# A change to a kernel

A Trainium2 kernel in raw Bass. Each change is traced through the code before it is run; then its result is given, and at the end why.

## The inputs

From the reference program:

~~~python
D_MODEL = 1024
BATCH = 1
SEQ = 512
DEPTH = 1
HEAD_DIM = 64
N_SB_HEADS = 8
N_FOX_HEADS = 8
SB_WIDTH = N_SB_HEADS * HEAD_DIM
FOX_WIDTH = N_FOX_HEADS * HEAD_DIM
MIX_WIDTH = SB_WIDTH + FOX_WIDTH
IN_WIDTH = 3 * SB_WIDTH + 3 * FOX_WIDTH + N_FOX_HEADS
D_FF = 2816
BLOCK_Q = 128
N_MOD = 9
EPS = 1e-6
CHUNK = 64
N_META = 16
Q_BLOCK = 128
GLA_HEADS = 4
GLA_DK = 64
GLA_DV = 128
GLA_GATE_RANK = 16
GLA_TAU = 16.0
GLA_QK = GLA_HEADS * GLA_DK
GLA_VW = GLA_HEADS * GLA_DV
MLA_HEADS = 4
MLA_Q_RANK = 256
MLA_KV_RANK = 128
MLA_NOPE = 128
MLA_ROPE = 64
MLA_V = 128
MLA_OUT = MLA_HEADS * MLA_V
ROPE_BASE = 10000.0
D_MIX = GLA_VW + MLA_OUT
IN_WIDTHS = (GLA_QK, GLA_QK, GLA_VW, GLA_VW, GLA_GATE_RANK, MLA_Q_RANK, MLA_KV_RANK, MLA_ROPE)
D_IN = sum(IN_WIDTHS)
N_GROUPS = 8
EXPERTS_PER_GROUP = 8
N_EXPERTS = N_GROUPS * EXPERTS_PER_GROUP
TOP_K = 2
D_EXPERT = 512
MOE_BLOCK = 128
_drawn_inputs = setup_inputs
def setup_inputs(seed=0):
    out = dict(first_inputs(seed))
    for name, value in second_inputs(seed + 1).items():
        if name != "x":
            out[name + "_2"] = value
    return out
def setup_inputs(seed=0):
    import zlib
    import numpy as np
    out = dict(_drawn_inputs(seed))
    spreads = {}
    factors = {'g_ffn1': 4.005,
     'g_mix': 2.908,
     'g_q': 6.484,
     'g_k': 7.056,
     'g_ffn2': 4.01,
     'mix_norm_2': 3.181,
     'gla_b_a_2': 2.67,
     'gla_out_norm_2': 4.666,
     'mla_q_norm_2': 8.0,
     'mla_kv_norm_2': 8.0,
     'ffn_norm_2': 2.772,
     'router_group_b_2': 6.252,
     'router_expert_b_2': 21.369,
     'final_norm_2': 7.98}
    for name, (base, spread) in spreads.items():
        noise = np.random.default_rng([zlib.crc32(name.encode()), seed]).standard_normal(out[name].shape)
        drawn = base * np.exp(spread * noise) if base else spread * noise
        out[name] = jnp.asarray(drawn.astype(out[name].dtype))
    for name, factor in factors.items():
        out[name] = (out[name] * factor).astype(out[name].dtype)
    return out
~~~

## The kernel

This version passes the check below. Parts that the changes do not touch are left out, as marked.

~~~python
from contextlib import ExitStack
import numpy as np
import concourse.bass as bass
from concourse import mybir
ALU = mybir.AluOpType
ACT = mybir.ActivationFunctionType
F32 = mybir.dt.float32
I32 = mybir.dt.int32
U32 = mybir.dt.uint32
AX_X = mybir.AxisListType.X
P = 128
D = 1024
KC = D // P
SEQ = 512
META = 16
TOK = SEQ + META
# ... lines 17 to 19 left out
HD = 64
N_SLOT = 6
SLOT = 4096
TILE_AT = [0, 128, 384, 768]
# ... lines 24 to 27 left out
COLS = {}
def _cols():
    at = 0
# ... lines 31 to 38 left out
LOG_EXP = "natural_log_exp_and_others"
GH = 4
CHUNK = 64
# ... lines 42 to 46 left out
NG, NE = 8, 64
DE = 512
CAP = 32
QUAD = 4
N_ASG = 2 * SEQ
MAX_BLOCKS = NE + (N_ASG - NE) // CAP
MAX_QUADS = (MAX_BLOCKS + QUAD - 1) // QUAD
NT = SEQ // P
CONST = {}
def constant_tables():
# ... lines 57 to 75 left out
    rows = np.zeros((P, TOK), np.float32)
    rows[:] = np.concatenate([np.cos(angle)] * 4, axis=0)
    parts.append(("rope_cos", rows))
    rows = np.zeros((P, TOK), np.float32)
# ... lines 80 to 86 left out
    at = 0
# ... lines 88 to 97 left out
        before = (self.filled[s], self.freed[s])
# ... lines 99 to 101 left out
def build(nc, a, out):
    ctx = ExitStack()
    with ctx:
        def sb(name, shape, dt=F32):
            return ctx.enter_context(nc.sbuf_tensor(name, shape, dt))
        def sem(name):
            return ctx.enter_context(nc.semaphore(name))
# ... lines 109 to 122 left out
        ps = ctx.enter_context(nc.psum_tensor("ps", [P, 8, 512], F32))
        def const(name):
            at, n = CONST[name]
            return cst[:, at:at + n]
        def col(name, j=None):
            at, n = COLS[name]
            return cols[:, at:at + n] if j is None else cols[:, at + j:at + j + 1]
        ident, ones = const("ident"), const("ones")
        c_act = small[:, 0:8]
        c_exp = small[:, 8:16]
        scale = [small[:, 16 + 8 * r:24 + 8 * r] for r in range(3)]
        gate = [small[:, 40 + 8 * r:48 + 8 * r] for r in range(3)]
        eps_col = sb("eps_col", [P, 1])
# ... lines 136 to 155 left out
        Z_AT = [(0, 0), (0, P), (1, 0), (2, 0)]
# ... lines 157 to 253 left out
        glst = sb("glst", [P, 64])
# ... lines 255 to 257 left out
        h2 = part(0, 4096).rearrange("p (t d) -> p t d", t=NT)
        u2 = part(4096, 4096).rearrange("p (t d) -> p t d", t=NT)
        turned = [part(9216 + D * j, D).rearrange("p (k t) -> p k t", k=KC) for j in range(2)]
        picked_rows = [part(10240 + 256 * j, 256) for j in range(2)]
        gain_row = part(8192, D)
# ... lines 263 to 265 left out
        rb = hT[:, :, :].rearrange("p k t -> p (k t)")
        expert_ix = sb("expert_ix", [1, P], I32)
        pairs_ix = sb("pairs_ix", [1, 4], I32)
        mo = xT[:, :, :].rearrange("p k t -> p (k t)")
        xsT = mo[:, 0:1024].rearrange("p (k s) -> p k s", k=KC)
        ys = mo[:, 1024:2048]
        mo2 = hT[:, :, :].rearrange("p k t -> p (k t)")
        sg = [part(9216 + 512 * j, 512)[0:CAP] for j in range(2)]
        hrow = [mo2[0:CAP, 2432 + 512 * j:2944 + 512 * j] for j in range(2)]
        hid = [mo2[:, 3456 + P * j:3456 + P * (j + 1)].rearrange("p (c s) -> p c s", c=4) for j in range(2)]
        gate_rows = mo2[:, 3712:4224].rearrange("p (t m) -> p t m", t=NT)
# ... lines 277 to 285 stand in the diff
            for m in shape:
                n *= m
            ap = rb[:, at[0]:at[0] + n]
            at[0] += n
            if len(shape) == 1:
                return ap
            names = "abcd"[:len(shape)]
            return ap.rearrange("p (" + " ".join(names) + ") -> p " + " ".join(names),
                                **{c: m for c, m in zip(names[1:], shape[1:])})
        lg = scratch(NT, 72)
        t8, ghot, hot1, hot2, el, hots = (scratch(NT, 8) for _ in range(6))
# ... lines 297 to 310 left out
        assert at[0] <= 2432
        sq_row = part(9216 + 512, D)
# ... lines 313 to 365 left out
        s_my = sem("expert_down_done")
        s_eg = sem("expert_sigmoid_ready")
        s_hd = sem("expert_hidden_ready")
        s_ha = sem("expert_hidden_rows_ready")
        s_ta = sem("expert_hidden_turned")
        s_yc = sem("expert_rows_ready")
        s_oh = sem("quad_rows_hot_ready")
        s_gh = sem("quad_gates_hot_ready")
        s_gt = sem("quad_gates_turned")
        s_gtc = sem("quad_gates_copied")
        s_cmb = sem("combined_on_tensor")
        s_sum = sem("combined_added")
# ... lines 378 to 386 left out
        UNITS = [(3, ROPE_AT, ROPE + A_LOW, True, kr[0:ROPE, :]), (3, 2 * P, P, True, kv),
# ... lines 388 to 419 left out
        def mla_z(un):
            _, t = MLA_UNITS[un]
            at = mla_at(un)
# ... lines 423 to 434 left out
        N_ITEM = FC // 2
        N_DOWN = KC // 2
        HALF = SEQ // 2
# ... lines 438 to 448 left out
        def down_view(d):
            at = 18432 if d % 2 == 0 else 12288
# ... lines 451 to 463 left out
        SUMS = 4 * (N_ITEM + N_DOWN)
# ... lines 465 to 490 left out
        def value(q, each, more):
            return q[0] * each + (q[1] * each + more)
        def before(q):
            return (q[0], q[1] - 1)
        def behind(q):
            return (q[0], q[1] + 1)
        block = ctx.enter_context(nc.Block())
        @block.sync
        def _(sp):
# ... lines 500 to 506 left out
            sp.dma_start(ring[4][0:META, 0:D], a["meta_tokens_2"]).then_inc(s_meta, 16)
# ... lines 508 to 518 left out
            def ffn(r):
# ... lines 520 to 522 left out
                def gate_up(n):
                    for g, w in enumerate((wg, wu)):
                        sp.dma_start(gu_view(n % 2)[:, g], w[:, :, n * 256:(n + 1) * 256]).then_inc(s_gw[n % 2], 16)
                def down(d):
                    sp.dma_start(down_view(d), wd[:, :, d * 256:(d + 1) * 256]).then_inc(s_dw[d % 2], 16)
# ... lines 528 to 556 left out
            def pair_weights(p):
                s = PAIR_SLOT[p]
                at = (0 if p < 4 else 1536) + p % 4 * P
                view = ring[s][:, 0:KC * 384].rearrange("p (k w n) -> p k w n", k=KC, w=3)
                sp.wait_ge(freed[s], u.take(s, 3)[1])
                for w in range(3):
                    sp.dma_start(view[:, :, w], w_in[:, :, at + w * 512:at + w * 512 + P]).then_inc(filled[s], 16)
# ... lines 564 to 574 left out
            for n in (3, 0, 2, 1):
# ... lines 576 to 585 left out
                if n == 3:
                    sp.wait_ge(freed[1], u.take(1, 5)[1])
                    sp.dma_start(w_a2, a["gla_w_a2_2"][0]).then_inc(filled[1], 16)
                    for k in range(2):
                        rows = a["mla_w_qb_2"][0][k * P:(k + 1) * P, :].rearrange("p (h n) -> p h n", h=GH)
                        sp.dma_start(w_qb[:, k, 0:GH * P].rearrange("p (h n) -> p h n", h=GH), rows[:, :, 0:P]).then_inc(filled[1], 16)
                        sp.dma_start(w_qb[:, k, GH * P:].rearrange("p (h n) -> p h n", h=GH), rows[:, :, P:]).then_inc(filled[1], 16)
# ... lines 593 to 613 left out
            sp.dma_start(gain_row, a["ffn_norm_2"].to_broadcast([P, D])).then_inc(s_row, 16)
# ... lines 615 to 626 left out
            sp.dma_start(early_down, experts[1][2][:, 0:D]).then_inc(s_early, 16)
# ... lines 628 to 633 left out
            for n, done in enumerate((s_mg, s_mu)):
                sp.wait_ge(done, 3)
                gate_or_up(0, n, 3)
            sp.wait_ge(s_my, 3)
            sp.dma_start(ring[2][:, D:], experts[1][2][:, D:]).then_inc(filled[2], 16)
            for n, done in enumerate((s_mg, s_mu)):
                sp.wait_ge(done, 4)
                gate_or_up(1, n, 4)
            sp.wait_ge(s_my, 4)
# ... lines 643 to 645 left out
            def gate_up_in(j, block):
                e = sp.value_load(expert_ix[0:1, bass.ds(block, 1)], min_val=0, max_val=NE - 1)
                for n, done in enumerate((s_mg, s_mu)):
                    sp.wait_ge(done, block + 1)
                    gate_or_up(j, n, e)
            def down_in(j, block):
                e = sp.value_load(expert_ix[0:1, bass.ds(block, 1)], min_val=0, max_val=NE - 1)
                sp.wait_ge(s_my, block + 1)
                down_rows(j, e)
            sp.dma_start(gain_row, a["final_norm_2"].to_broadcast([P, D])).then_inc(s_row, 16)
# ... lines 656 to 663 left out
            for t in range(NT):
                sp.wait_ge(s_fin, t + 1)
                sp.dma_start(out[0, t * P:(t + 1) * P, :], h2[:, t, :]).then_inc(s_out, 16)
            sp.wait_ge(s_out, 16 * NT)
        @block.tensor
        def _(pe):
# ... lines 670 to 724 left out
            def gate_up(r, n):
                w = gu_view(n % 2)
                x_bank, y_bank, z_bank = block_banks(n + 1)
                low, high = w[:, :, 0:4, :], w[:, :, 4:8, :]
                def product(bank, lhs, rhs, first=False):
                    for g in range(2):
                        for k in range(4):
                            if n == 0 and first and g == 0 and bank is not y_bank:
                                pe.wait_ge(s_hn, normed_count(2 * r, 0, k + (0 if bank is x_bank else 4)))
                            last = mm(bank[:, g], lhs[:, g, k], rhs[:, k], start=(first and g == 0 and k == 0), stop=(k == 3),
                                      skip_group_check=True)
                    last.then_inc(s_pr, 1)
                sums, copies = SUMS * r + 4 * n, 4 * (N_ITEM * r + n)
                pe.wait_ge(s_gw[n % 2], gu_filled(r, n))
                if n >= 2:
                    pe.wait_ge(s_hid, 4 * (N_ITEM * r + n - 1))
                product(x_bank, low[..., 0:P], tok_block(0, 0), True)
                product(z_bank, high[..., 0:P], tok_block(1, 0), True)
                def mod_turns():
                    for m in MODS[n - 1]:
                        pe.wait_ge(s_macc, m + 1)
                        mod_turn(m)
                if r == 0 and n == N_ITEM - 1:
                    mod_turns()
                pe.wait_ge(s_snap, copies + 1)
                pe.wait_ge(s_ws, sums + 2)
                if n == 0:
                    pe.wait_ge(s_ts, TOKEN_SUMS * r + 2)
                product(x_bank, gu_sum(1), tok_sum(1))
                product(y_bank, gu_sum(0), tok_sum(0), True)
                pe.wait_ge(s_snap, copies + 2)
                pe.wait_ge(s_ws, sums + 3)
                if n == 0:
                    pe.wait_ge(s_ts, TOKEN_SUMS * r + 3)
                product(x_bank, low[..., P:2 * P], tok_block(0, 1))
                pe.wait_ge(s_snap, copies + 3)
                pe.wait_ge(s_ws, sums + 4)
                product(y_bank, gu_sum(2), tok_block(1, 1))
                if r == 0 and 0 < n < N_ITEM - 1:
                    mod_turns()
                pe.wait_ge(s_snap, copies + 4)
                if n == 0:
                    pe.wait_ge(s_ts, TOKEN_SUMS * r + 4)
                product(x_bank, high[..., P:2 * P], tok_sum(2))
            def down(r, d):
                w = down_view(d)
                x_bank, y_bank, z_bank = (ps[:, b, 0:HALF] for b in BANKS[d % 2])
                def product(bank, lhs, rhs, first=False):
                    for f in range(N_ITEM):
                        last = mm(bank, lhs[:, f], rhs[:, f], start=(first and f == 0), stop=(f == N_ITEM - 1), skip_group_check=True)
                    last.then_inc(s_pr, 1)
                sums, added, hidden, tokens = SUMS * r + 4 * (N_ITEM + d), N_PROD * (N_DOWN * r + d), 4 * N_ITEM * r, TOKEN_SUMS * r + 4
                pe.wait_ge(s_dw[d % 2], down_filled(r, d))
                if d == 0:
                    pe.wait_ge(s_hid, hidden + 4 * N_ITEM - 3)
                if d >= 2:
                    pe.wait_ge(s_dp, added - N_PROD)
                product(x_bank, w[:, 0::2, 0:P], hid_block(0, 0), True)
                if d == 0:
                    pe.wait_ge(s_hid, hidden + 4 * N_ITEM)
                product(z_bank, w[:, 1::2, 0:P], hid_block(1, 0), True)
                pe.wait_ge(s_dp, added + 1)
                pe.wait_ge(s_ws, sums + 2)
                if d == 0:
                    pe.wait_ge(s_ts, tokens + 3)
                product(x_bank, down_sum[1], hid_sum[1])
                product(y_bank, down_sum[0], hid_sum[0], True)
                pe.wait_ge(s_dp, added + 3)
                pe.wait_ge(s_ws, sums + 3)
                if d == 0:
                    pe.wait_ge(s_ts, tokens + 4)
                product(x_bank, w[:, 0::2, P:2 * P], hid_block(0, 1))
                pe.wait_ge(s_dp, added + 4)
                pe.wait_ge(s_ws, sums + 4)
                product(y_bank, down_sum[2], hid_block(1, 1))
                pe.wait_ge(s_dp, added + 5)
                if d == 0:
                    pe.wait_ge(s_ts, tokens + 5)
                product(x_bank, w[:, 1::2, P:2 * P], hid_sum[2])
# ... lines 804 to 824 left out
            def scores(h):
# ... lines 826 to 834 left out
                for t in range(4):
                    n = P * (t + 1)
                    b, at = Z_AT[t]
                    last = mm(ps[:, b, at:at + n], q[:, t * P:(t + 1) * P], k[:, 0:n], start=True, stop=True)
                last.then_inc(s_z, 1)
            def turn(h):
# ... lines 841 to 843 left out
                for (q, k), b in BLOCK_AT.items():
                    at = TILE_AT[q] + k * P
# ... lines 846 to 849 left out
            def head_out(h):
                p, lo = h // 2, h % 2 * HD
# ... lines 852 to 913 left out
            for h in range(N_HEAD):
# ... lines 915 to 925 left out
                elif h < 15:
# ... lines 927 to 929 left out
                    for d in range(3 * (h - 13), 3 * (h - 13) + 3):
                        bank = 7 - (d % 3) % 2
# ... lines 932 to 939 left out
                        mix(d, bank, 0, 4).then_inc(s_wo, 1)
# ... lines 941 to 1002 left out
            def chunk_update(*chunks):
# ... lines 1004 to 1009 left out
                for p in range(2):
                    for n in chunks:
                        t, lo, rows = (0, 0, META) if n == 0 else (1 + (n - 1) // 2, (n - 1) % 2 * CHUNK, CHUNK)
# ... lines 1013 to 1174 left out
            for t in range(NT):
# ... lines 1176 to 1183 left out
                for k in range(KC):
                    last = nc.tensor.transpose(ps[:, b + k // 4, (k % 4) * P:(k % 4 + 1) * P],
                                               xT[:, k, META + t * P:META + (t + 1) * P], ident)
# ... lines 1187 to 1206 left out
            for n in range(6):
                mm(ps[:, n % 2, :], ident, ones.unsqueeze(1).to_broadcast([P, 4, P]), start=True, stop=True)
            pe.wait_ge(s_M, 1)
            mm(ps[:, 7, 0:NT * NE], const("strict_t"), Mh.rearrange("p t e -> p (t e)"), start=True, stop=True, skip_group_check=True)
            mm(ps[:, 7, NE:(NT + 1) * NE], ones, Mc.rearrange("p t e -> p (t e)"), start=False, stop=True,
               skip_group_check=True).then_inc(s_rk, 1)
            def pick_rows(hot):
                for k in range(KC):
                    for t in range(NT):
                        last = mm(flat[:, 2048 + k * P:2048 + (k + 1) * P], u2[:, t, k * P:(k + 1) * P],
                                  hot[:, t, :], start=(t == 0), stop=(t == NT - 1))
                last.then_inc(s_xt, 1)
            def pick_first(b):
# ... lines 1220 to 1223 left out
                for t in range(NT):
                    for g in range(4):
                        last = mm(ps[g * CAP:(g + 1) * CAP, 4 + b % 2, 0:256], first_hot[:, t, b, :], u2[:, t, g * 256:(g + 1) * 256],
                                  start=(t == 0), stop=(t == NT - 1))
                last.then_inc(s_xt, 1)
            def turn_first(b):
                pe.wait_ge(s_pkc, b + 1)
                for c in range(2):
                    last = nc.tensor.transpose(ps[:, 4 + b % 2, 256 + c * P:256 + (c + 1) * P],
                                               picked_rows[b % 2][:, c * P:(c + 1) * P], ident)
# ... lines 1234 to 1236 left out
            pe.drain().then_inc(s_my, 2)
            first = [u.take(s, 1)[0] for s in range(N_SLOT)]
            def gate_up(i, q, after_hidden=True, start=False):
                j = i % 2
                if start:
                    pe.wait_ge(s_xtc, i + 1)
                elif i == 0:
                    pe.wait_ge(s_xtc, value(q, 1, QUAD))
                m = i if start and i < 2 else (i + 1) % 2
                w = [[ring[3 * m + g][:, k * DE:(k + 1) * DE] for k in range(KC)] for g in range(2)]
                if start and i == 2:
                    pe.wait_ge(s_early, 112)
                    w = [early_gate, early_up]
                else:
                    for g in range(2):
                        pe.wait_ge(filled[3 * m + g], value(q, 32, first[3 * m + g] + (16 if start and i < 2 else (0, 16, 16, 32)[i])))
                for k in range(KC):
                    if k == KC - 1 and after_hidden:
                        pe.wait_ge(s_ha, value(q, 4, i))
                    for g in range(2):
                        for h in range(2):
                            at = 64 * g + 32 * h
                            last = mm(ps[at:at + CAP, j, 0:256], xsT[:, k, i * CAP:(i + 1) * CAP], w[g][k][:, 256 * h:256 * (h + 1)],
# ... lines 1260 to 1272 stand in the diff
                if third:
# ... lines 1274 to 1280 stand in the diff
                pe.wait_ge(s_gh, value(q, 1, 1))
                for t in range(NT):
                    last = nc.tensor.transpose(ps[:, 4, t * P:(t + 1) * P], gate_hot[:, t, :], ident)
                last.then_inc(s_gt, 1)
            def combine(q):
                pe.wait_ge(s_yc, value(q, 4, 4))
                for n in range(2 * NT):
                    if n >= 2:
# ... lines 1289 to 1294 stand in the diff
                    turn_first(1)
                    pe.wait_ge(s_be, 1)
                    nc.tensor.transpose(ps[0:1, 3, 0:P], expert_col, ident).then_inc(s_tb, 1)
                gate_up(1, q, start=start)
                if start:
                    pick_first(2)
                    pick_first(3)
                    turn_first(2)
                else:
                    combine(before(q))
                turn_hidden(0)
                down(0, q)
                if start:
                    turn_first(3)
                    pe.wait_ge(s_pos, 2)
                    pe.wait_ge(s_bet, 2)
# ... lines 1311 to 1316 stand in the diff
                gate_up(3, q, start=start)
# ... lines 1318 to 1330 stand in the diff
            turn_first(0)
            gate_up(0, (0, 0), False, start=True)
            quad((0, 0), start=True)
            n_more = pe.value_load(pairs_ix[0:1, 1:2], min_val=NE // QUAD - 2, max_val=MAX_QUADS - 2)
# ... lines 1335 to 1341 stand in the diff
            act.wait_ge(s_cols, 16)
            av(c_exp, col("c"), ACT.Exp, scale=-1.0).then_inc(s_act, 1)
            for t in (1, 3):
                act.wait_ge(s_tr, t + 1)
                av(xT[:, :, META + t * P:META + (t + 1) * P],
                   ps[:, 2 * t:2 * t + 2, :].rearrange("p b (k n) -> p (b k) n", k=4), ACT.Copy).then_inc(s_tro, 1)
            act.wait_ge(s_trc, 2)
            act.wait_ge(s_tro, 2)
            act.drain()
            def norm_std(r):
# ... lines 1352 to 1354 left out
                nc.scalar.preload_act_table_set(LOG_EXP)
# ... lines 1356 to 1367 left out
                for b, (h0, w) in enumerate(HALVES[r]):
                    act.wait_ge(s_ss, KC - 1 + std_count(r, b))
                    av(rstd[:, h0:h0 + w], ps[:, b, 0:w], ACT.Ln, scale=1.0 / D, bias=eps_col[:, 0:1]).then_inc(s_lms, 1)
                    act.wait_ge(s_lms, std_count(r, b))
                    av(rstd[:, h0:h0 + w], rstd[:, h0:h0 + w], ACT.Exp, scale=-0.5).then_inc(s_std, 1)
            def norm_scaled(r):
# ... lines 1374 to 1377 left out
                for b, (t0, w) in enumerate(HALVES[r]):
                    for k in range(KC):
                        rows = hT[:, k, t0:t0 + w]
                        act.wait_ge(s_nx, normed_count(r, b, k))
                        av(rows, rows, ACT.Identity, scale=scale[r][:, k:k + 1],
                           bias=modT[:, 24 * r + k:24 * r + k + 1]).then_inc(s_hn, 1)
            def ffn(r):
                for n in range(N_ITEM):
# ... lines 1386 to 1392 left out
                    av(snap[0], x_bank, ACT.Copy).then_inc(s_snap, 1)
# ... lines 1394 to 1398 left out
                    av(snap[1], x_bank, ACT.Copy).then_inc(s_snap, 1)
# ... lines 1400 to 1402 left out
                    av(snap[2], y_bank, ACT.Copy).then_inc(s_snap, 1)
                    act.wait_ge(s_pr, gu_done(r, n, M7))
                    av(snap[3], x_bank, ACT.Copy).then_inc(s_snap, 1)
# ... lines 1406 to 1416 left out
            av(mod_part[:, 0:2, :], ps[:, 4:6, :], ACT.Copy).then_inc(s_mrow, 1)
# ... lines 1418 to 1424 left out
            steps = [1]
            def link(ins):
                ins.then_inc(s_act, 1)
                steps[0] += 1
                act.wait_ge(s_act, steps[0])
            def queries_out(p):
                act.wait_ge(s_q, p + 1)
                av(qb[p % 2], ps[:, 7 if p == 0 else 6, :], ACT.Copy, scale=HD ** -0.5).then_inc(s_qc, 1)
            def keys_out(p):
                act.wait_ge(s_k, p + 1)
                av(kb[p % 2], ps[:, 6 if p == 0 else 7, :], ACT.Copy).then_inc(s_kc, 1)
            def values_out(p):
                act.wait_ge(s_v, p + 1)
                av(vt[p % 2].rearrange("p t n -> p (t n)"), ps[:, 5 if p == 0 else 6, :], ACT.Copy).then_inc(s_vc, 1)
            def raw_out(p, m):
# ... lines 1440 to 1445 left out
                av(raw[m], src, ACT.Copy).then_inc((s_qc, s_kc)[m], 1)
            def deviation(p, m):
                act.wait_ge(s_qss, 2 * (p - 4) + m + 1)
                av(eb[:, m, :], ps[:, 7, :], ACT.Ln, scale=1.0 / HD, bias=eps_col[:, 0:1]).then_inc(s_qstd, 1)
                act.wait_ge(s_qstd, 2 * (p - 4) + m + 1)
                av(eb[:, m, :], eb[:, m, :], ACT.Exp, scale=-0.5).then_inc(s_qinv, 1)
            def softplus_log(h):
# ... lines 1453 to 1456 left out
                av(buf1, buf1, ACT.Ln, bias=1.0).then_inc(s_sp, 1)
            def stick_weights(h):
                act.wait_ge(s_zz, h + 1)
                av(buf2, buf1, ACT.Exp).then_inc(s_p, 1)
# ... lines 1461 to 1475 left out
            for h in range(N_HEAD):
                p, n = h // 2, h + 1
                act.wait_ge(s_pt, h + 1)
                av(PT[:, 4:10, :].rearrange("p (b m) q -> p b (m q)", b=2), ps[:, 4:6, 0:384], ACT.Copy).then_inc(s_ptc, 1)
# ... lines 1480 to 1483 left out
                if h == 0:
                    av(fB, fB, ACT.Ln, bias=1.0).then_inc(s_f1, 1)
# ... lines 1486 to 1506 left out
            def unit_copy(n):
                act.wait_ge(s_p2, n + 1)
                scale = HD ** -0.5 if UNITS[n][0] == 0 else 1.0
                av(unit_dst(n), unit_psum(n), ACT.Copy, scale=scale).then_inc(s_p2c[1], 1)
            def gate_pair_exp(pair):
# ... lines 1512 to 1517 left out
                av(gexp, gexp, ACT.Exp, scale=-1.0).then_inc(s_gex, 1)
            act.wait_ge(s_p2, U_KA + 1)
            b = unit_bank(U_KA)
            av(halves(aL[0:A_LOW, :]), ps[ROPE:ROPE + A_LOW, b:b + 2, 0:TOK // 2], ACT.Copy).then_inc(s_p2c[1], 1)
# ... lines 1522 to 1525 left out
            av(km, km, ACT.Ln, bias=1.0).then_inc(s_dsp, 1)
            unit_copy(U_QL)
            act.wait_ge(s_S, 1)
            av(km, Sc, ACT.Exp, scale=1.0 / 16).then_inc(s_dx, 1)
            av(glst[:, 0:18].rearrange("p (c n) -> p c n", c=2), Sc[:, :, META - 1::CHUNK], ACT.Exp, scale=-1.0 / 16).then_inc(s_dx, 1)
            av(eb[:, :, :], Sc[:, :, META:TOK], ACT.Exp, scale=-1.0 / 16).then_inc(s_dx, 1)
            act.wait_ge(s_S, 2)
            av(kd, kd, ACT.Exp, scale=1.0 / 16).then_inc(s_dx, 1)
# ... lines 1534 to 1541 left out
            av(tmp[:, 0, :], tmp[:, 0, :], ACT.Exp, scale=-0.5).then_inc(s_lstd, 1)
# ... lines 1543 to 1547 left out
            av(kdtok[0:META, 0, :], ps[0:META, 4, 0:256], ACT.Copy).then_inc(s_ktc, 1)
# ... lines 1549 to 1557 left out
            def mla_unit_copy(n):
# ... lines 1559 to 1561 left out
                if kind == 0:
                    av(qn[:, h, :], ps[:, b, :], ACT.Copy, scale=MLA_SCALE).then_inc(s_mtc, 1)
                else:
                    av(halves(kn[h]), ps[:, b:b + 2, 0:264], ACT.Copy).then_inc(s_mtc, 1)
            for p in range(2):
# ... lines 1567 to 1572 left out
                for j in range(2):
# ... lines 1574 to 1577 left out
                    av(orst[j], orst[j], ACT.Exp, scale=-0.5).then_inc(s_gstd, 1)
                mla_unit_copy(5 * p + 4)
            def mla_value(t):
                act.wait_ge(s_mt, t + 1)
                av(mv[0:TILEN[t], t, :], ps[0:TILEN[t], 6 + t % 2, :], ACT.Copy).then_inc(s_mtc, 1)
            def mla_exp(un):
                n = META + P * (MLA_UNITS[un][1] + 1)
                act.wait_ge(s_mb, GH // 2 + un + 1)
                av(PB[un % 2][:, 0:n], mla_z(un), ACT.Exp, bias=glst[:, 20 + un % 2:21 + un % 2],
                   accum_out=glst[:, 22 + un % 2:23 + un % 2]).then_inc(s_me, 1)
# ... lines 1588 to 1593 left out
            for un in range(GH * NT):
                _, t = MLA_UNITS[un]
                act.wait_ge(s_mt, 5 + un + 1)
                av(mPT[0:META, 0, :], ps[0:META, 5, 0:P], ACT.Copy)
                av(mPT[:, 1:2 + t, :].rearrange("p b q -> p (b q)"), ps[:, 4, 0:P * (t + 1)], ACT.Copy).then_inc(s_mtc, 1)
                if un + 2 < GH * NT:
                    mla_exp(un + 2)
            def mixed_in(t, g):
                b = 4 * (t % 2)
                act.wait_ge(s_ut, 2 * t + g + 1)
                av(turned[t % 2][:, 4 * g:4 * g + 4, :], ps[:, b + g, :].rearrange("p (k n) -> p k n", k=4), ACT.Copy)\
                    .then_inc(s_utc[g], 1)
            def row_root(t):
                act.wait_ge(s_h2, 2 * t + 2)
                av(u2[:, t, :], h2[:, t, :], ACT.Square, accum_out=glst[:, 48 + t:49 + t]).then_inc(s_rn, 1)
                act.wait_ge(s_rn, t + 1)
                av(glst[:, 52 + t:53 + t], glst[:, 48 + t:49 + t], ACT.Sqrt, scale=1.0 / D, bias=eps_col[:, 0:1]).then_inc(s_rnq, 1)
            for t in range(NT):
                b = 4 * (t % 2)
                act.wait_ge(s_xr, 3 * t + 1)
                av(h2[:, t, :].rearrange("p (b n) -> p b n", b=2), ps[:, b:b + 2, :], ACT.Copy).then_inc(s_xrc, 1)
# ... lines 1615 to 1624 left out
            av(rx[:, 0:NT * NG], rx[:, 0:NT * NG], ACT.Exp)
            av(rx[:, NT * NG:NT * NG + NT], rx[:, NT * NG:NT * NG + NT], ACT.Exp).then_inc(s_rx, 1)
            av(fox_s[:, 15:16], eps_col[:, 0:1], ACT.Sigmoid)
            def rows_in(q):
                act.wait_ge(s_xt, value(q, 1, QUAD))
                av(xsT.rearrange("p (b k) s -> p b (k s)", b=2), ps[:, 4:6, :], ACT.Copy).then_inc(s_xtc, 1)
            def gates_in(q):
                act.wait_ge(s_gt, value(q, 1, 1))
                av(gate_rows.rearrange("p t m -> p (t m)"), ps[:, 4, :], ACT.Copy).then_inc(s_gtc, 1)
            def gate_sigmoid(i, q):
                j = i % 2
                act.wait_ge(s_mg, value(q, 4, i + 3))
                for h in range(2):
                    last = av(sg[j][:, 256 * h:256 * (h + 1)], ps[CAP * h:CAP * (h + 1), j, 0:256], ACT.Sigmoid)
                last.then_inc(s_eg, 1)
            def rows_out(i, q):
                act.wait_ge(s_my, value(q, 4, i + 3))
                for g in range(4):
                    last = av(ys[i * CAP:(i + 1) * CAP, g * 256:(g + 1) * 256], ps[g * CAP:(g + 1) * CAP, 2 + i % 2, 0:256], ACT.Copy)
                last.then_inc(s_yc, 1)
            def quad(q, start=False, end=False):
                for i in range(QUAD):
                    if i < QUAD - 1:
                        gate_sigmoid(i + 1, q)
                        if start and i == 0:
                            first_in(2)
                            first_copied(3)
# ... lines 1652 to 1662 stand in the diff
            def first_in(b):
                act.wait_ge(s_ut, 2 * NT + b + 1)
                av(xsT[:, :, b * CAP:(b + 1) * CAP].rearrange("p (g c) s -> p c g s", c=2),
                   ps[:, 4 + b % 2, 256:512].rearrange("p (c g s) -> p c g s", c=2, g=4), ACT.Copy).then_inc(s_xtc, 1)
            first_copied(0)
            first_in(0)
            gate_sigmoid(0, (0, 0))
            first_copied(1)
            first_in(1)
            first_copied(2)
            quad((0, 0), start=True)
            act.wait_ge(s_bet, 1)
            n_more = act.value_load(pairs_ix[0:1, 1:2], min_val=NE // QUAD - 2, max_val=MAX_QUADS - 2)
            with act.Fori(0, n_more) as i:
# ... lines 1677 to 1686 stand in the diff
            steps = [0]
            vec_sem = [s_vec]
            def link(ins):
                ins.then_inc(vec_sem[0], 1)
                steps[0] += 1
                dve.wait_ge(vec_sem[0], steps[0])
            v.memset(eps_col[:, :], EPS).then_inc(s_o, 1)
            for t in (0, 2):
                dve.wait_ge(s_tr, t + 1)
                v.tensor_copy(xT[:, :, META + t * P:META + (t + 1) * P],
# ... lines 1697 to 1699 left out
            link(v.reciprocal(c_exp, c_act))
# ... lines 1701 to 1705 left out
            def norm_scale(r):
                v.scalar_tensor_tensor(out=scale[r], in0=modT[:, 24 * r + 8:24 * r + 16], scalar=1.0,
# ... lines 1708 to 1730 left out
            def norm(r):
                for b, (t0, w) in enumerate(HALVES[r]):
# ... lines 1733 to 1739 left out
            def gate_up_sum(r, n, i):
                w = gu_view(n % 2)
                done = SUMS * r + 4 * n
# ... lines 1743 to 1748 left out
                elif i == 1:
                    dve.wait_ge(s_ws, done + 1)
# ... lines 1751 to 1755 left out
                else:
                    dve.wait_ge(s_ws, done + 2)
# ... lines 1758 to 1778 left out
            def down_weight_sum(r, d, i):
                w = down_view(d)
                done = SUMS * r + 4 * (N_ITEM + d)
# ... lines 1782 to 1785 left out
                elif i == 1:
                    dve.wait_ge(s_ws, done + 1)
# ... lines 1788 to 1792 left out
                else:
                    dve.wait_ge(s_ws, done + 2)
# ... lines 1795 to 1814 left out
            def down_part(r, d, m, tile, half, bank, before=None):
# ... lines 1816 to 1819 left out
                rows = xT[:, k, META + HALF * half:META + HALF * (half + 1)]
# ... lines 1821 to 1929 left out
                    last = v.tensor_tensor(diag, diag, const("after"), ALU.add)
# ... lines 1931 to 1947 left out
            def head_copy(h):
                dve.wait_ge(s_pv, h + 1)
                rows = oT[h % 2 * HD:(h % 2 + 1) * HD, h // 2, :].rearrange("p (q n) -> p q n", q=4)
                out = ps[:, 3, :].rearrange("p (q n) -> p q n", q=4)
                v.tensor_copy(rows[:, 0::3, :], out[0:HD, 0::3, :])
                v.tensor_copy(rows[:, 1:3, :], out[HD:2 * HD, 1:3, :]).then_inc(s_o, 1)
            def normed(p, m):
# ... lines 1955 to 1957 left out
                for hh in range(2):
                    rows = slice(hh * HD, (hh + 1) * HD)
# ... lines 1960 to 2065 left out
            def state(n):
                dve.wait_ge(s_U, n + 1)
                for p in range(2):
                    for g in range(2):
                        lo = g * HD
# ... lines 2071 to 2110 left out
            def mla_max(un):
# ... lines 2112 to 2115 left out
                v.tensor_reduce(glst[:, 20 + un % 2:21 + un % 2], mla_z(un), AX_X, ALU.max, negate=True).then_inc(s_mb, 1)
            def mla_probs(un):
# ... lines 2118 to 2120 left out
                v.tensor_scalar(PB[un % 2][:, 0:n], PB[un % 2][:, 0:n], glst[:, 24 + un % 2:25 + un % 2], None, ALU.mult).then_inc(s_mp, 1)
# ... lines 2122 to 2140 left out
            def scaled_logits(t):
                dve.wait_ge(s_rnq, t + 1)
# ... lines 2143 to 2198 left out
            v.tensor_tensor(first_hot, first_rank.unsqueeze(3).to_broadcast([P, NT, QUAD, CAP]),
                            const("iota")[:, 0:CAP].unsqueeze(1).unsqueeze(1).to_broadcast([P, NT, QUAD, CAP]),
# ... lines 2201 to 2203 left out
            def hidden(i, q, n):
                j = i % 2
                dve.wait_ge(s_eg, value(q, 4, i + 1))
                for h in range(2):
                    last = v.tensor_tensor(sg[j][:, 256 * h:256 * (h + 1)], ps[CAP * h:CAP * (h + 1), j, 0:256],
# ... lines 2209 to 2213 left out
                dve.wait_ge(s_mu, value(q, 4, i + 3))
                for h in range(2):
                    last = v.tensor_tensor(hrow[j][:, 256 * h:256 * (h + 1)], ps[64 + CAP * h:64 + CAP * (h + 1), j, 0:256],
                                           sg[j][:, 256 * h:256 * (h + 1)], ALU.mult)
                last.then_inc(s_ha, 1)
            link(v.tensor_copy(cnt, ps[:, 7, NT * NE:(NT + 1) * NE]))
            link(v.tensor_scalar(nblk, cnt, float(CAP), None, ALU.is_gt))
            for m in range(2, SEQ // CAP):
                link(v.scalar_tensor_tensor(out=nblk, in0=cnt, scalar=float(CAP * m), in1=nblk, op0=ALU.is_gt, op1=ALU.add))
# ... lines 2223 to 2226 left out
            link(v.tensor_scalar(quad_no[0:1, :], const("block_first")[0:1, 0:MAX_QUADS], float(QUAD) / CAP, 1.0, ALU.mult, ALU.add))
# ... lines 2228 to 2231 left out
            for k, hot in enumerate((hot1, hot2)):
# ... lines 2233 to 2236 left out
            link(v.tensor_scalar(nblk, nblk, -1.0, float(CAP), ALU.add, ALU.mult))
            link(v.tensor_tensor(nblk, nblk, first_slot, ALU.subtract))
            link(v.scalar_tensor_tensor(out=slot, in0=rank, scalar=float(CAP), in1=nblk.unsqueeze(1).to_broadcast([P, NT, NE]),
# ... lines 2240 to 2245 left out
            v.tensor_copy(fox_s[:, 14:15], eps_col[:, 0:1]).then_inc(s_pos, 1)
# ... lines 2247 to 2251 left out
            link(v.reciprocal(gates[:, :, 0], gsum))
            v.tensor_tensor(gates[:, :, 1], gates[:, :, 0], e2, ALU.mult)
            def pick_quad():
                for k in range(2):
                    last = v.tensor_tensor(picked[k], pos[:, :, k].unsqueeze(2).to_broadcast([P, NT, P]),
                                           const("iota").unsqueeze(1).to_broadcast([P, NT, P]), ALU.is_equal)
                return last
            link(pick_quad())
            dve.wait_ge(s_tb, 1)
            v.tensor_copy(expert_ix[:, :], ps[0:1, 3, 0:P]).then_inc(s_bet, 1)
            dve.wait_ge(s_bet, 1)
            n_more = dve.value_load(pairs_ix[0:1, 1:2], min_val=NE // QUAD - 2, max_val=MAX_QUADS - 2)
            at = steps[0] - 1
            STEPS = 7
# ... lines 2266 to 2275 stand in the diff
                    dve.wait_ge(s_cmb, value(q, 8, n + 1))
                    v.tensor_tensor(h2[:, t, g * 512:(g + 1) * 512], ps[:, 4 + g, :], h2[:, t, g * 512:(g + 1) * 512],
                                    ALU.add).then_inc(s_sum, 1)
            def quad(q, start=False, end=False):
                if not start:
                    for t in range(NT):
                        add_rows(before(q), t)
                hidden_in(0, q)
                hidden(1, q, 2)
                for k in range(2):
                    last = v.tensor_tensor(picked[k], picked[k], gates[:, :, k].unsqueeze(2).to_broadcast([P, NT, P]), ALU.mult)
                step(last, q, 3)
                v.tensor_tensor(gate_hot, picked[0], picked[1], ALU.add).then_inc(s_gh, 1)
                hidden_in(1, q)
                hidden(2, q, 4)
                if not end:
# ... lines 2292 to 2320 stand in the diff
def kernel(**inputs):
    import concourse.bacc as _bacc
    from concourse.bass_utils import run_bass_kernel_spmd as _run
    nc = _bacc.Bacc("TRN2", target_bir_lowering=False, num_devices=1, dynamic_dma_scratch_size=4096)
    arrays = {name: np.ascontiguousarray(inputs[name]) for name in _INS}
    arrays["cols"] = np.ascontiguousarray(np.concatenate(
        [np.asarray(inputs[name]).reshape(-1, P) for name in COLS], axis=0).T)
    arrays["router_bias"] = np.concatenate([inputs["router_group_b_2"], inputs["router_expert_b_2"]], axis=1)
    arrays["final_norm_2"] = np.ascontiguousarray(inputs["final_norm_2"]).reshape(1, D)
    arrays["const"] = CONST_ARRAY
    args = {name: nc.dram_tensor(f"in_{name}", x.shape, mybir.dt.from_np(x.dtype), kind="ExternalInput").ap()
            for name, x in arrays.items()}
    out = nc.dram_tensor("out_0", (1, SEQ, D), F32, kind="ExternalOutput").ap()
# ... lines 2334 to 2336 left out
~~~

## The check

Each version is built for the chip and then run in the instruction-level simulator with its race detector on. The run must end, and the outputs must be finite and agree with the reference within bounds. A version can fail by a data race, a semaphore race, a deadlock, NaN or inf, wrong values, a read of memory that it has not written, or a refusal by the build. The simulator fills memory that was never written with NaN and refuses most reads of bytes that still belong to an earlier tile. The race detector takes semaphore waits and drains, with what follows from them, as order. Queue order serves between TensorE's matmuls and transposes, except in the row-tile case below; on another engine it does not order a compute instruction's write after an earlier compute instruction's read, whatever the distance. It also counts as data races, when nothing orders them, two engines on one PSUM bank and 32-partition quadrant, reads included; two matmuls from different row tiles of one tiling mode into one bank and quadrant; and two Pool instructions in which different Q7 cores both read or both write the same 16 partitions, the cores being counted from each operand's start partition. A wait on an engine's compute instruction covers its earlier compute instructions. Most reads of SBUF or PSUM bytes last written under another tensor's name are refused, padding included.

## Change 1, to the kernel above

~~~diff
--- before.py
+++ after.py
@@ -277,9 +277,13 @@
         picked = [mo[:, 2048 + 512 * k:2560 + 512 * k].rearrange("p (t s) -> p t s", t=NT) for k in range(2)]
         quad_hot = mo[:, 3072:3584].rearrange("p (t s) -> p t s", t=NT)
         gate_hot = mo[:, 3584:4096].rearrange("p (t s) -> p t s", t=NT)
+        gate_last = [picked[k] for k in range(2)]
+        y_last = [mo[:, 3072 + 256 * k:3328 + 256 * k] for k in range(2)]
+        LAST_AT = {2: (3, 0, 3, 256), 3: (1, 0, 1, 256)}
+        def last_banks(t):
+            return ps[:, 4 * (1 - t // 2):4 * (1 - t // 2) + 4, t % 2 * 256:(t % 2 + 1) * 256]
         s_rn = sem("mean_square_ready")
         s_rnq = sem("row_root_ready")
-        s_vec2 = sem("vector_last_step")
         at = [0]
         def scratch(*shape):
             n = 1
@@ -1260,13 +1264,15 @@
                                       start=(k == 0), stop=(k == KC - 1))
                         if k == KC - 1:
                             last.then_inc((s_mg, s_mu)[g], 1)
-            def turn_hidden(j):
+            def turn_hidden(j, bank=None, at=0):
                 for c in range(4):
-                    last = nc.tensor.transpose(ps[:, 6 + j, c * CAP:(c + 1) * CAP], hrow[j].rearrange("p (m c) -> p c m", c=4)[:, c, :],
+                    last = nc.tensor.transpose(ps[:, 6 + j if bank is None else bank, at + c * CAP:at + (c + 1) * CAP], hrow[j].rearrange("p (m c) -> p c m", c=4)[:, c, :],
                                                ident[0:CAP, 0:CAP])
                 last.then_inc(s_ta, 1)
-            def down(i, q, third=False):
+            def down(i, q, third=False, bank=None, at=0):
                 j = i % 2
+                if bank is None:
+                    bank = 2 + j
                 pe.wait_ge(filled[3 * j + 2], value(q, 32, first[3 * j + 2] + 16 + 16 * (i // 2)))
                 pe.wait_ge(s_hd, value(q, 4, i + 1))
                 w = [ring[3 * j + 2][:, D * c:D * (c + 1)] for c in range(4)]
@@ -1274,7 +1280,7 @@
                     w = [early_down] + w[1:]
                 for c in range(4):
                     for g in range(4):
-                        last = mm(ps[g * CAP:(g + 1) * CAP, 2 + j, 0:256], hid[j][:, c, :], w[c][:, g * 256:(g + 1) * 256],
+                        last = mm(ps[g * CAP:(g + 1) * CAP, bank, at:at + 256], hid[j][:, c, :], w[c][:, g * 256:(g + 1) * 256],
                                   start=(c == 0), stop=(c == 3))
                 last.then_inc(s_my, 1)
             def turn_gates(q):
@@ -1289,6 +1295,55 @@
                         pe.wait_ge(s_sum, value(q, 8, n - 1))
                     mm(ps[:, 4 + n % 2, :], gate_rows[:, n // 2, :], ys[:, n % 2 * 512:(n % 2 + 1) * 512], start=True,
                        stop=True).then_inc(s_cmb, 1)
+            def last_gates(i, bank, q):
+                for t in range(NT):
+                    for g in range(4):
+                        last = mm(ps[g * CAP:(g + 1) * CAP, bank, t * P:(t + 1) * P], gate_hot[:, t, i * CAP:(i + 1) * CAP], ident,
+                                  start=True, stop=True, skip_group_check=True)
+                last.then_inc(s_gt, 1)
+            def early_rows(t, g):
+                mm(last_banks(t)[:, g, :], gate_rows[0:2 * CAP, t, :], ys[0:2 * CAP, g * 256:(g + 1) * 256], start=(t % 2 == 0), stop=True,
+                   skip_group_check=True)
+            def last_rows(t, i, done=False):
+                for g in range(4):
+                    last = mm(last_banks(t)[:, g, :], gate_last[i - 2][g * CAP:(g + 1) * CAP, t, :],
+                              y_last[i - 2][g * CAP:(g + 1) * CAP, :], start=False, stop=True, skip_group_check=True)
+                    if done:
+                        last.then_inc(s_cmb, 1)
+            def last_half(q):
+                pe.wait_ge(s_sum, value(q, 8, 0))
+                turn_gates(q)
+                last_gates(2, 5, q)
+                pe.wait_ge(s_ha, value(q, 4, 3))
+                pe.wait_ge(s_yc, value(q, 4, 2))
+                last_gates(3, 0, q)
+                turn_hidden(0, *LAST_AT[2][2:])
+                pe.wait_ge(s_gtc, value(q, 1, 2))
+                for g in range(4):
+                    for t in range(2):
+                        early_rows(t, g)
+                pe.wait_ge(s_gtc, value(q, 1, 3))
+                for g in (0, 2):
+                    for t in range(2, NT):
+                        early_rows(t, g)
+                gate_up(3, q)
+                down(2, q, False, *LAST_AT[2][:2])
+                pe.wait_ge(s_ha, value(q, 4, 4))
+                mm(ps[:, 1, 256:256 + P], ident, ident, start=True, stop=True)
+                turn_hidden(1, *LAST_AT[3][2:])
+                down(3, q, False, *LAST_AT[3][:2])
+                pe.wait_ge(s_yc, value(q, 4, 3))
+                for t in range(2):
+                    last_rows(t, 2)
+                pe.wait_ge(s_yc, value(q, 4, 4))
+                for t in range(2):
+                    last_rows(t, 3, t == 1)
+                for g in (1, 3):
+                    for t in range(2, NT):
+                        early_rows(t, g)
+                for i in (2, 3):
+                    for t in range(2, NT):
+                        last_rows(t, i, i == 3 and t == NT - 1)
             def quad(q, start=False, end=False):
                 if start:
                     pick_first(1)
@@ -1311,6 +1366,9 @@
                 gate_up(2, q, start=start)
                 turn_hidden(1)
                 down(1, q)
+                if end:
+                    last_half(q)
+                    return
                 if not start:
                     pe.wait_ge(s_sum, value(q, 8, 0))
                 turn_gates(q)
@@ -1318,13 +1376,9 @@
                 turn_hidden(0)
                 down(2, q, third=start)
                 pe.wait_ge(s_gtc, value(q, 1, 1))
-                if not end:
-                    pe.wait_ge(s_oh, value(q, 1, 1))
-                    pick_rows(quad_hot)
-                    gate_up(0, behind(q))
-                else:
-                    pe.wait_ge(s_ha, value(q, 4, 4))
-                    mm(ps[:, 7, 0:P], ident, ident, start=True, stop=True)
+                pe.wait_ge(s_oh, value(q, 1, 1))
+                pick_rows(quad_hot)
+                gate_up(0, behind(q))
                 turn_hidden(1)
                 down(3, q)
             pick_first(0)
@@ -1335,7 +1389,6 @@
             with pe.Fori(0, n_more) as i:
                 quad((i, 1))
             quad((n_more, 1), end=True)
-            combine((n_more, 1))
         @block.scalar
         def _(act):
             av = nc.scalar.activation
@@ -1652,11 +1705,26 @@
                             first_in(3)
                     elif not end:
                         gate_sigmoid(0, behind(q))
-                    rows_out(i, q)
+                    if end and i == 2:
+                        nc.scalar.preload_act_table_set(LOG_EXP)
+                    if end and i >= 2:
+                        last_rows_out(i, q)
+                    else:
+                        rows_out(i, q)
                     if i == 1:
                         gates_in(q)
+                        if end:
+                            last_gates_in(2, 5, q)
+                            last_gates_in(3, 0, q)
                     if i == 2 and not end:
                         rows_in(behind(q))
+            def last_rows_out(i, q):
+                bank, at = LAST_AT[i][:2]
+                act.wait_ge(s_my, value(q, 4, i + 3))
+                av(y_last[i - 2], ps[:, bank, at:at + 256], ACT.Copy).then_inc(s_yc, 1)
+            def last_gates_in(i, bank, q):
+                act.wait_ge(s_gt, value(q, 1, i))
+                av(gate_last[i - 2].rearrange("p t s -> p (t s)"), ps[:, bank, :], ACT.Copy).then_inc(s_gtc, 1)
             def first_copied(b):
                 act.wait_ge(s_xt, b + 1)
                 av(picked_rows[b % 2], ps[:, 4 + b % 2, 0:256], ACT.Copy).then_inc(s_pkc, 1)
@@ -1677,10 +1745,12 @@
                 quad((i, 1))
             quad((n_more, 1), end=True)
             for t in range(NT):
-                act.wait_ge(s_sum, value((n_more, 1), 8, 2 * t + 2))
+                act.wait_ge(s_sum, value((n_more, 1), 8, t + 1))
                 av(sq_row, h2[:, t, :], ACT.Square, accum_out=glst[:, 32 + t:33 + t]).then_inc(s_rn, 1)
                 act.wait_ge(s_rn, NT + t + 1)
-                av(glst[:, 36 + t:37 + t], glst[:, 32 + t:33 + t], ACT.Sqrt, scale=1.0 / D, bias=eps_col[:, 0:1]).then_inc(s_rnq, 1)
+                av(glst[:, 36 + t:37 + t], glst[:, 32 + t:33 + t], ACT.Ln, scale=1.0 / D, bias=eps_col[:, 0:1]).then_inc(s_rnq, 1)
+                act.wait_ge(s_rnq, NT + 2 * t + 1)
+                av(glst[:, 40 + t:41 + t], glst[:, 36 + t:37 + t], ACT.Exp, scale=-0.5).then_inc(s_rnq, 1)
         @block.vector
         def _(dve):
             v = nc.vector
@@ -2266,10 +2336,10 @@
             def step(ins, q, n):
                 ins.then_inc(s_vec, 1)
                 dve.wait_ge(s_vec, value(q, STEPS, at + n))
-            def hidden_in(i, q):
+            def hidden_in(i, q, bank=None, at=0):
                 j = i % 2
                 dve.wait_ge(s_ta, value(q, 4, i + 1))
-                v.tensor_copy(hid[j].rearrange("p c s -> p (c s)"), ps[:, 6 + j, 0:4 * CAP]).then_inc(s_hd, 1)
+                v.tensor_copy(hid[j].rearrange("p c s -> p (c s)"), ps[:, 6 + j if bank is None else bank, at:at + 4 * CAP]).then_inc(s_hd, 1)
             def add_rows(q, t):
                 for g in range(2):
                     n = 2 * t + g
@@ -2292,29 +2362,32 @@
                     step(v.tensor_scalar(pos, pos, -float(P), None, ALU.add), q, 5)
                     step(pick_quad(), q, 6)
                     v.tensor_tensor(quad_hot, picked[0], picked[1], ALU.add).then_inc(s_oh, 1)
-                hidden_in(2, q)
+                hidden_in(2, q, *(LAST_AT[2][2:] if end else ()))
                 hidden(3, q, 5 if end else 7)
-                hidden_in(3, q)
+                hidden_in(3, q, *(LAST_AT[3][2:] if end else ()))
                 if not end:
                     hidden(0, behind(q), 1)
             quad((0, 0), start=True)
             with dve.Fori(0, n_more) as i:
                 quad((i, 1))
             quad((n_more, 1), end=True)
-            steps[0] = 0
-            vec_sem[0] = s_vec2
             def final_row(t):
-                dve.wait_ge(s_rnq, NT + t + 1)
-                link(v.reciprocal(glst[:, 40 + t:41 + t], glst[:, 36 + t:37 + t]))
+                dve.wait_ge(s_rnq, NT + 2 * t + 2)
                 if t == 0:
                     dve.wait_ge(s_row, 32)
                 v.scalar_tensor_tensor(out=h2[:, t, :], in0=h2[:, t, :], scalar=glst[:, 40 + t:41 + t], in1=gain_row,
                                        op0=ALU.mult, op1=ALU.mult).then_inc(s_fin, 1)
-            for t in range(NT):
-                add_rows((n_more, 1), t)
-                if t >= 1:
-                    final_row(t - 1)
-            final_row(NT - 1)
+            def add_last(t):
+                dve.wait_ge(s_cmb, value((n_more, 1), 8, 4 * (t // 2 + 1)))
+                rows = h2[:, t, :].rearrange("p (b n) -> p b n", b=4)
+                v.tensor_tensor(rows, last_banks(t), rows, ALU.add).then_inc(s_sum, 1)
+            add_last(0)
+            add_last(1)
+            final_row(0)
+            add_last(2)
+            add_last(3)
+            for t in range(1, NT):
+                final_row(t)
 _INS = ["x", "w_mod", "w1_gate", "w1_up", "w1_down", "w_in", "b_f", "w_o", "w2_gate", "w2_up", "w2_down", "meta_tokens_2",
         "w_in_2", "gla_w_a2_2", "mla_w_qb_2", "mla_w_kvb_2", "w_out_2", "ffn_norm_2", "router_group_w_2", "router_expert_w_2",
         "expert_w_gate_2", "expert_w_up_2", "expert_w_down_2"]
~~~

### Trace

1. Hunks in order.
   - Names: `gate_last` aliases `picked`, `y_last` covers mo 3072:3584 (quad_hot's bytes), `LAST_AT` and `last_banks` are added, `s_vec2` goes.
   - PE helpers: `turn_hidden` and `down` take a bank and offset.
   - PE additions: `last_gates`, `early_rows`, `last_rows`, `last_half`; semaphores s_gt, s_gtc, s_cmb, s_sum, s_yc, s_ha.
   - PE `quad`: the end case leaves through `last_half`; the trailing `combine` goes.
   - ACT: `last_rows_out`, `last_gates_in`, a table preload, and Ln/Exp instead of Sqrt (s_rnq twice per row).
   - DVE: `hidden_in` takes a bank; `add_last` replaces `add_rows`, and the reciprocal goes.

2. Arithmetic. `last_gates(i,...)` gives ident-product copies of `gate_hot[:, t, i*CAP:(i+1)*CAP]` transposed, once per quadrant g: 32 slots by 128 tokens. `down` leaves column chunk g of block i on quadrant g, and `y_last` keeps that layout. `last_rows` multiplies quadrant g of both into chunk g. `early_rows` contracts slots 0:64, which are blocks 0 and 1. `add_last` views h2 as four chunks of 256 against `last_banks(t)`, [128,4,256]. All four blocks are counted once.

3. Counts, q=(n_more,1), written as offsets from the base n_more+1 quads. s_gt: turn_gates +1, last_gates +2, +3; ACT waits `value(q, 1, i)` = +2, +3. s_gtc rises +1, +2, +3 in ACT order; PE waits +2, +3. s_cmb has 8 per earlier quad; `done` adds four for t=1 and four for t=3; DVE waits `4 * (t // 2 + 1)`, 4, 4, 8, 8. s_sum has 8(n_more+1) after `add_rows(before(q), t)`; ACT then waits t+1. s_rnq: 4 from row_root, then two per row; the ACT wait is 4+2t+1 and the DVE wait 4+2t+2. All agree, and each semaphore keeps one incrementing engine.

4. Can the queues wait in a circle? PE stops at s_ha +3, which needs hidden(2), which needs gate_sigmoid(2); ACT issues that before `last_gates_in`. s_yc +2 needs rows_out(1), also earlier on ACT. ACT then waits s_gt +3, issued by PE right after those waits. gate_up(3) follows s_gtc +3, and gate_sigmoid(3) follows `last_gates_in(3)` on ACT. hidden_in(2) needs the third turn_hidden, which precedes gate_up(3). `final_row(0)` sits before `add_last(2)` on DVE, but needs ACT row 0, which needs s_sum +1, and the unchanged wait on `s_row`. No circle.

5. Banks before the early products. Bank 4 is turned gates, bank 5 is last_gates(2); the earlier combine in them is closed by `pe.wait_ge(s_sum, value(q, 8, 0))`. Bank 0 held gate_up(2), closed by s_ha +3. Bank 3 held down(1), closed by s_yc +2. Banks 6 and 7 held turned hidden rows, closed by the s_hd waits in down(0) and down(1). early_rows for t=0,1 writes 4..7 after s_gtc +2, so ACT has left 4 and 5. Banks 0 and 2 for t=2,3 follow s_gtc +3 and s_yc +2 (down(0) in bank 2 was copied).

6. Banks 1 and 3 later. gate_up(3) fills bank 1, and the filler `mm(ps[:, 1, 256:256 + P]...` follows s_ha +4, when sigmoid and hidden(3) have read it. Block 2 turns into bank 3 at 256, and hidden_in(2) reads it before down(2), which waits s_hd +3. Block 3 does the same in bank 1. Early products for g=1,3 come after s_yc +4, when both `y_last` copies are done. While ACT reads bank 3, PE touches bank 1 and, after s_yc +3, banks 4..7. While DVE reads 4..7 for t=0,1, PE writes 0..3. No two engines meet.

7. Accumulation bits. The Trainium skill's PSUM page says a starting matmul clears the bits of the whole bank over its quadrants. For each g the even t starts, columns 0:256; the odd t has start=False and finds clear bits, so it overwrites 256:512. Nothing later starts in banks 4..7, or in 0 and 2 after their early products: gate_up(3), filler, turns and downs use 1 and 3 only. Banks 1 and 3 get theirs after the last down. `last_rows` therefore adds onto set bits. `last_gates` restarts per t, but each column is written by one matmul, so cleared bits cost nothing.

8. Row tiles. `last_rows` uses rows 32g:32g+32 and always bank 4+g or g, so two 32-row tiles never share a bank within that function. turn_hidden is a 32-row tile at row 0 writing banks 3, 1, 6 and 7; do tiles 1 and 3 meet it there? Those turns are read by hidden_in and PE waits on s_hd before it writes those banks again, so they are ordered.

9. Banks 1 and 3 at t=2,3 remain: `early_rows(t, 3)` on rows 0:64, then `last_rows` on rows 96:128, with no wait between. The modes differ (64-row against 32-row), whereas the stated conflict is between row tiles of one mode. The skill's TensorE page says matmuls start and complete in program order. The several 32-row matmuls of other g before it are in the queue too. A stricter reading of "except across row tiles" would make this a race, so a residue stays. The filler into bank 1 followed by a 32-row turn is also cross-mode, but its 128 rows include the turn's rows.

10. SBUF reuse. `gate_last` overwrites `picked`: its last reader is the gate_hot add, then s_gh to PE, s_gt to ACT; ordered. `y_last` overwrites quad_hot, last read by PE's pick_rows in the previous quad; ACT's s_my wait covers it. hid[0] for block 2 is written after s_ta +3, issued after down(0). All are views of the same tensors, so no name changes. h2 in `add_last` follows the earlier add_rows through s_sum, PE and s_cmb.

11. Operands. ACT and DVE read PSUM in fp32, matmul outputs are 256 or 128 columns within a bank, and operand row starts 0/32/64/96 are those the TensorE page names. `add_last` has one PSUM input.

12. Final norm. Ln of mean plus eps, then Exp at -0.5, is the reciprocal root; Exp waits on Ln's s_rnq, and `final_row` on Exp's. The preload comes after gate_sigmoid(3), the last sigmoid. The removed link calls had no other printed waiter on `s_vec2`.

13. Forecast: the counts, banks, bits and reuse close. The riskiest access is the 64-row early product followed by 32-row `last_rows` in bank 3; differing modes and matmul program order close it, with some doubt. A pass is expected, a data race there being the chief alternative.

Verdict before the run: it passes the check (chance of passing: 72 in 100).

### Result

The version passed the check. It also gave the right result on a Trainium2 chip.

## Why change 1 passed

A near version failed with a data race:

~~~text
PsumBankConflict: PSUM bank conflict (core 0): PE WRITE(ps) and the earlier PE WRITE(ps) both use PSUM bank 4, partitions 0-31, and nothing orders them: the earlier instruction is PE instruction #7612 and engine PE is only synchronized with PE instructions through #7595. PSUM collision: two Tensor Engine matmuls from different row tiles (stationary operands at SBUF partitions 0 and 32, tiling mode 32x128) write the same PSUM bank quadrant (partitions 0-127 and 0-127) without ordering. The PE array runs different row tiles of one tiling mode concurrently; on trn2 this is NRT error 1004 (PSUM_COLLISION) at 4 or more fp32 columns per matmul and silently wrong sums at 1-2 columns.
[cut]
~~~

From that version to this one (the hunks that bear on the fault; one other is left out):

~~~diff
--- before.py
+++ after.py
@@ -281,8 +281,6 @@
         y_last = [mo[:, 3072 + 256 * k:3328 + 256 * k] for k in range(2)]
         LAST_AT = {2: (3, 0, 3, 256), 3: (1, 0, 1, 256)}
-        PAIR_BANKS = [(4, 5), (6, 7), (0, 2), (1, 3)]
-        def pair_of_banks(t):
-            lo, hi = PAIR_BANKS[t]
-            return ps[:, lo:hi + 1:hi - lo, :]
+        def last_banks(t):
+            return ps[:, 4 * (1 - t // 2):4 * (1 - t // 2) + 4, t % 2 * 256:(t % 2 + 1) * 256]
         s_rn = sem("mean_square_ready")
         s_rnq = sem("row_root_ready")
@@ -1304,13 +1302,13 @@
                                   start=True, stop=True, skip_group_check=True)
                 last.then_inc(s_gt, 1)
-            def first_half_rows(t, g):
-                mm(ps[:, PAIR_BANKS[t][g], :], gate_rows[0:2 * CAP, t, :], ys[0:2 * CAP, g * 512:(g + 1) * 512], start=True, stop=True,
+            def early_rows(t, g):
+                mm(last_banks(t)[:, g, :], gate_rows[0:2 * CAP, t, :], ys[0:2 * CAP, g * 256:(g + 1) * 256], start=(t % 2 == 0), stop=True,
                    skip_group_check=True)
-            def last_rows(t, i):
+            def last_rows(t, i, done=False):
                 for g in range(4):
-                    last = mm(ps[:, PAIR_BANKS[t][g // 2], g % 2 * 256:(g % 2 + 1) * 256],
-                              gate_last[i - 2][g * CAP:(g + 1) * CAP, t, :],
+                    last = mm(last_banks(t)[:, g, :], gate_last[i - 2][g * CAP:(g + 1) * CAP, t, :],
                               y_last[i - 2][g * CAP:(g + 1) * CAP, :], start=False, stop=True, skip_group_check=True)
-                return last
+                    if done:
+                        last.then_inc(s_cmb, 1)
             def last_half(q):
                 pe.wait_ge(s_sum, value(q, 8, 0))
@@ -1332,13 +1334,15 @@
                 down(3, q, False, *LAST_AT[3][:2])
                 pe.wait_ge(s_yc, value(q, 4, 3))
-                for t in range(NT - 1):
+                for t in range(2):
                     last_rows(t, 2)
                 pe.wait_ge(s_yc, value(q, 4, 4))
-                for t in range(NT - 1):
-                    last_rows(t, 3).then_inc(s_cmb, 1)
-                for g in range(2):
-                    first_half_rows(NT - 1, g)
-                last_rows(NT - 1, 2)
-                last_rows(NT - 1, 3).then_inc(s_cmb, 1)
+                for t in range(2):
+                    last_rows(t, 3, t == 1)
+                for g in (1, 3):
+                    for t in range(2, NT):
+                        early_rows(t, g)
+                for i in (2, 3):
+                    for t in range(2, NT):
+                        last_rows(t, i, i == 3 and t == NT - 1)
             def quad(q, start=False, end=False):
                 if start:
@@ -2375,11 +2379,12 @@
                                        op0=ALU.mult, op1=ALU.mult).then_inc(s_fin, 1)
             def add_last(t):
-                dve.wait_ge(s_cmb, value((n_more, 1), 8, t + 1))
-                rows = h2[:, t, :].rearrange("p (b n) -> p b n", b=2)
-                v.tensor_tensor(rows, pair_of_banks(t), rows, ALU.add).then_inc(s_sum, 1)
-            for t in range(NT - 1):
-                add_last(t)
+                dve.wait_ge(s_cmb, value((n_more, 1), 8, 4 * (t // 2 + 1)))
+                rows = h2[:, t, :].rearrange("p (b n) -> p b n", b=4)
+                v.tensor_tensor(rows, last_banks(t), rows, ALU.add).then_inc(s_sum, 1)
+            add_last(0)
+            add_last(1)
             final_row(0)
-            add_last(NT - 1)
+            add_last(2)
+            add_last(3)
             for t in range(1, NT):
                 final_row(t)
~~~

The easiest place to break is `last_rows`: its four matmuls per token tile take operands from `g * CAP:(g + 1) * CAP`, four 32-row tiles that the PE array may run together. Here each writes `last_banks(t)[:, g, :]`, bank 4+g for t=0,1 and bank g for t=2,3, so a bank holds one such tile.

The near version wrote `ps[:, PAIR_BANKS[t][g // 2], ...]`: for t=0, g=0 and g=1 both landed in bank 4, operands at partitions 0 and 32 with no wait between. The message names exactly bank 4, partitions 0 and 32, mode 32x128; the pair is likely the first two matmuls of `last_rows(0, 2)`. Separate columns did not help.

The rule is in the message and on the skill's PSUM page: different row tiles of one tiling mode must not write one bank and quadrant unordered. The message and the page agree.

The new layout splits each token tile over four banks, two tiles per bank, hence `start=(t % 2 == 0)`. With `done` all four tiles raise `s_cmb`, and `add_last` waits for all: `4 * (t // 2 + 1)`. The 64-row `early_rows` before a 32-row tile in one bank is another tiling mode; this version passed with it and gave the right result on the chip.

The trace in hindsight. The forecast was right. Step 8 decided it: "always bank 4+g or g", so no two 32-row tiles of `last_rows` share a bank. That is the fault the near version had.

Step 11 is false where it says "matmul outputs are 256 or 128 columns": `turn_hidden` writes `CAP` = 32 columns per transpose. The operands remain legal.

Recounted, the `s_cmb` targets 4, 4, 8, 8, the `s_rnq` waits 4+2t+1 and 4+2t+2, and the bank uses in steps 5 to 7 hold.

The result settles step 9's doubt for this checker: the unwaited 64-row then 32-row writes in banks 1 and 3 are not flagged. Step 3's four from `row_root` rest on calls in left-out lines; the old wait `NT + t + 1` on `s_rnq` agrees with that count.

To carry over. When small-row matmuls of one tiling mode taken from different 32-partition row groups are packed for accumulation with nothing ordering them, check that each row tile writes its own PSUM bank and quadrant, since disjoint columns do not separate them.
